# A change to a kernel

A Trainium2 kernel in Tile. Each change is traced through the code before it is run; then its result is given, and at the end why.

## The inputs

From the reference program:

~~~python
D_MODEL = 1024
BATCH = 1
SEQ = 512
DEPTH = 2
GRID_W = 64
CTX_LEN = 256
MIX_WIDTH = D_MODEL
RET_WIDTH = MIX_WIDTH // 2
POOL_WIDTH = MIX_WIDTH - RET_WIDTH
RET_HEADS = 4
RET_HEAD_DIM = RET_WIDTH // RET_HEADS
RET_CHUNK = 128
POOL_WINDOWS = (2, 4, 8, 16)
POOL_GROUPS = len(POOL_WINDOWS)
POOL_GROUP_DIM = POOL_WIDTH // POOL_GROUPS
IN_PROJ_WIDTH = 4 * RET_WIDTH + POOL_WIDTH
IN_PROJ_SPLITS = (RET_WIDTH, 2 * RET_WIDTH, 3 * RET_WIDTH, 4 * RET_WIDTH)
N_GROUPS = 4
EXPERTS_PER_GROUP = 8
N_EXPERTS = N_GROUPS * EXPERTS_PER_GROUP
TOP_K = 2
EXPERT_FF = D_MODEL // 2
MOE_BLOCK = 128
ROPE_BASE = 10000.0
NORM_EPS = 1e-6
kernel_name = "hybrid_retention_pool_hmoe_dit"
_drawn_inputs = setup_inputs
def setup_inputs(seed: int = 0) -> dict:
    key = jax.random.key(seed)
    ks = jax.random.split(key, 24)
    f32 = jnp.float32
    def nrm(k, shape, scale):
        return jax.random.normal(k, shape, f32) * scale
    gamma0 = 1.0 - 2.0 ** (-5.0 - np.arange(RET_HEADS, dtype=np.float32))
    logit0 = jnp.asarray(np.log(gamma0 / (1.0 - gamma0)), f32)
    return {
        "x": nrm(ks[0], (BATCH, SEQ, D_MODEL), 1.0),
        "c": nrm(ks[1], (BATCH, D_MODEL), 1.0),
        "ctx": nrm(ks[2], (BATCH, CTX_LEN, D_MODEL), 1.0),
        "c_ctx": nrm(ks[3], (D_MODEL,), 1.0),
        "ada_w": nrm(ks[4], (DEPTH, D_MODEL, 6 * D_MODEL), 0.5 * D_MODEL ** -0.5),
        "ada_b": nrm(ks[5], (DEPTH, 6 * D_MODEL), 0.02),
        "norm1_g": 1.0 + nrm(ks[6], (DEPTH, D_MODEL), 0.1),
        "w_in": nrm(ks[7], (DEPTH, D_MODEL, IN_PROJ_WIDTH), D_MODEL ** -0.5),
        "decay_fwd": logit0[None, :] + nrm(ks[8], (DEPTH, RET_HEADS), 0.05),
        "decay_bwd": logit0[None, :] + nrm(ks[9], (DEPTH, RET_HEADS), 0.05),
        "pool_w": nrm(ks[10], (DEPTH, POOL_GROUPS, POOL_GROUP_DIM, POOL_GROUP_DIM), POOL_GROUP_DIM ** -0.5),
        "pool_scale": 1.0 + nrm(ks[11], (DEPTH, POOL_WIDTH), 0.1),
        "w_out": nrm(ks[12], (DEPTH, MIX_WIDTH, D_MODEL), MIX_WIDTH ** -0.5),
        "norm2_g": 1.0 + nrm(ks[13], (DEPTH, D_MODEL), 0.1),
        "router_g_w": nrm(ks[14], (DEPTH, D_MODEL, N_GROUPS), D_MODEL ** -0.5),
        "router_g_b": nrm(ks[15], (DEPTH, N_GROUPS), 0.01),
        "router_e_w": nrm(ks[16], (DEPTH, D_MODEL, N_EXPERTS), D_MODEL ** -0.5),
        "router_e_b": nrm(ks[17], (DEPTH, N_EXPERTS), 0.01),
        "exp_w_gate": nrm(ks[18], (DEPTH, N_EXPERTS, D_MODEL, EXPERT_FF), D_MODEL ** -0.5),
        "exp_w_up": nrm(ks[19], (DEPTH, N_EXPERTS, D_MODEL, EXPERT_FF), D_MODEL ** -0.5),
        "exp_w_down": nrm(ks[20], (DEPTH, N_EXPERTS, EXPERT_FF, D_MODEL), EXPERT_FF ** -0.5),
        "final_norm_g": 1.0 + nrm(ks[21], (D_MODEL,), 0.1),
    }
def setup_inputs(seed=0):
    import zlib
    import numpy as np
    out = dict(_drawn_inputs(seed))
    spreads = {}
    factors = {'router_g_b': 32.017, 'router_e_b': 6.64}
    for name, (base, spread) in spreads.items():
        noise = np.random.default_rng([zlib.crc32(name.encode()), seed]).standard_normal(out[name].shape)
        drawn = base * np.exp(spread * noise) if base else spread * noise
        out[name] = __import__('jax').numpy.asarray(drawn.astype(out[name].dtype))
    for name, factor in factors.items():
        out[name] = (out[name] * factor).astype(out[name].dtype)
    return out
~~~

## The kernel

This version passes the check below. Parts that the changes do not touch are left out, as marked.

~~~python
import math
from contextlib import ExitStack
import concourse.bass as bass
import concourse.tile as tile
from concourse import mybir
from concourse._compat import with_exitstack
F32 = mybir.dt.float32
F16 = mybir.dt.float16
BF16 = mybir.dt.bfloat16
I32 = mybir.dt.int32
AF = mybir.ActivationFunctionType
ALU = mybir.AluOpType
AX = mybir.AxisListType
ET = mybir.EngineType
D = 1024
NLAT = 512
NCTX = 256
DEPTH = 2
H = 4
KC = 8
NE = 32
FF = 512
CAP = 96
WS = 64.0
IWS = 1.0 / WS
VS = 1024.0
# ... lines 27 to 39 stand in the diff
    pd = ctx.enter_context(tc.tile_pool(name="d", bufs=1, space=bass.MemoryType.DRAM))
# ... lines 41 to 46 stand in the diff
        return ps_.tile(shape, dt, name=name, tag="S")
    def P(shape, name="pt"):
        return pp.tile(shape, F32, name=name, tag="P")
    V, A, Q, T = nc.vector, nc.scalar, nc.gpsimd, nc.tensor
    modr = [pd.tile([4, 2, D], F32, name=f"modr{l}") for l in range(DEPTH)]
    xs = [pd.tile([6 * 128, D], F32, name=f"xs{l}") for l in range(DEPTH)]
    items = []
    def ada_item(l, s, c):
        return ("ada", l, s, c), a["ada_w"][l, :, s * 2048:(s + 1) * 2048].rearrange(
            "(p c) f -> p c f", c=KC)[:, c, :], [128, 2048]
# ... lines 57 to 59 left out
    def wout_item(l, n, hf):
        return ("wout", l, n, hf), a["w_out"][l, hf * 512:(hf + 1) * 512, n * 512:(n + 1) * 512].rearrange(
            "(c p) f -> p c f", p=128), [128, 4, 512]
    def exp_item(l, e, m, hf):
        if m < 2:
            src = a[("exp_w_gate", "exp_w_up")[m]][l, e, hf * 512:(hf + 1) * 512, :].rearrange(
                "(c p) f -> p c f", p=128)
            return ("exp", l, e, m, hf), src, [128, 4, 512]
# ... lines 68 to 83 stand in the diff
        if l:
            items += [ada_item(*q) for q in ada_pre]
        for n in range(20):
            mi, sub = divmod(n, 4)
            if sub < 2 and mi < 4:
                items.append(win_item(l, MATS[mi + 1], sub))
            if mi == 4 and sub >= 2:
# ... lines 91 to 103 stand in the diff
    def get(*key):
        assert items[st["ng"]][0] == key, (items[st["ng"]][0], key)
        if key not in raws:
            st["depth"] = max(st["depth"], 1)
            pump()
        t = raws.pop(key)
        st["ng"] += 1
        return t
    cf = pc.tile([128, a["cf"].shape[1]], F32, name="cf")
    cv = pc.tile([128, KC, 2], F32, name="cv")
    sel = pc.tile([128, KC, 32], F32, name="sel")
    x_src = a["x"][0]
    c_src = a["ctx"][0]
    def x_tile_src(i):
        return x_src[i * 128:(i + 1) * 128, :] if i < 4 else c_src[(i - 4) * 128:(i - 3) * 128, :]
    nc.sync.dma_start(out=cv, in_=a["cvec"])
    xt = []
    for j in range(3):
        t = G([128, 2, D], F32, "x")
        for i2 in range(2):
# ... lines 124 to 131 stand in the diff
        nonlocal o_
        r = cf[:, o_:o_ + n]
        o_ += n
# ... lines 135 to 145 stand in the diff
    par = pc.tile([128, a["par"].shape[1]], F32, name="par")
    nc.scalar.dma_start(out=par, in_=a["par"])
    rw = par[:, 0:2 * KC * 36].rearrange("p (l c n) -> p l c n", l=2, c=KC)
    rb = par[:, 576:576 + 72].rearrange("p (l n) -> p l n", l=2)
    psc = par[:, 648:656].rearrange("p (l g) -> p l g", l=2)
    dec = par[:, 656:672]
    V.memset(sel, 0.0)
# ... lines 153 to 172 stand in the diff
    V.tensor_scalar(u, dec, -1.0, None, op0=ALU.mult)
    V.tensor_tensor(u, u, dec, op=ALU.max)
    A.activation(u, u, AF.Exp, scale=-1.0)
    V.tensor_scalar(z, u, 2.0, None, op0=ALU.add)
    V.reciprocal(z, z)
    V.tensor_tensor(z, z, u, op=ALU.mult)
    V.tensor_tensor(z2, z, z, op=ALU.mult)
    V.memset(acc, 1.0 / 19.0)
    for n in range(17, 0, -2):
        V.tensor_tensor(acc, acc, z2, op=ALU.mult)
        V.tensor_scalar(acc, acc, 1.0 / n, None, op0=ALU.add)
    V.tensor_tensor(acc, acc, z, op=ALU.mult)
    V.tensor_scalar(lg, dec, 0.0, None, op0=ALU.min)
# ... lines 186 to 195 stand in the diff
    def ada_chunk(l, s, c):
        if c == 0:
            bt = W([128, 512], F32, "adab")
            nc.sync.dma_start(out=bt, in_=a["adab"][l, s])
            gt = W([128, 512], F32, "adag")
            nc.sync.dma_start(out=gt, in_=a["gm"][l, s])
            adaps[l, s] = (P([128, 512], "adap"), bt, gt)
        raw = get("ada", l, s, c)
        pt, bt, gt = adaps[l, s]
# ... lines 205 to 211 left out
        V.tensor_tensor(bt, pt, bt, op=ALU.add)
# ... lines 213 to 215 left out
        else:
            for j in range(4):
                sec = 2 * (s - 1) + j // 2
                nc.sync.dma_start(out=modr[l][sec, :, (j % 2) * 512:(j % 2 + 1) * 512],
                                  in_=bt[32 * j:32 * j + 2, :])
    def ada_columns():
        while ada_late:
            l, bt = ada_late.pop()
            for j in range(4):
                tp = P([128, 4, 32], "abp")
                for m in range(4):
# ... lines 227 to 234 stand in the diff
        sq = W([128, D], BF16, "sqj")
        ss = S([128, 1], F32, "ss")
        A.activation(sq, xin, AF.Square, accum_out=ss)
        V.tensor_scalar(ss, ss, 1.0 / D, EPS, op0=ALU.mult, op1=ALU.add)
        Q.tensor_tensor(ss, ss, mhalf[:, 0:1], op=ALU.pow)
        return ss
    def conv_half(t, hi, lo):
        A.activation(hi, t, AF.Copy, scale=WS)
        V.scalar_tensor_tensor(lo, t, WS, hi, op0=ALU.mult, op1=ALU.subtract)
# ... lines 244 to 247 left out
        hi, lo = convs[kind, l, g]
# ... lines 249 to 252 left out
        T.matmul(o, lhsT=lh, rhs=rh, start=first, stop=False)
        T.matmul(o, lhsT=lh, rhs=rl, start=False, stop=False)
        T.matmul(o, lhsT=ll, rhs=rh, start=False, stop=last)
    def split(hi, lo, src, eng=None):
        A.activation(hi, src, AF.Copy)
        (eng or V).tensor_tensor(lo, src, hi, op=ALU.subtract)
# ... lines 259 to 263 left out
        for v, t0, nt in SEGS:
# ... lines 265 to 276 left out
    def mod_flush(keep=0):
# ... lines 278 to 283 left out
        sc = abT[l][:, 8 + c, v:v + 1]
        sh = abT[l][:, c, v:v + 1]
        hi = hTh[:, c, :] if v == 0 else hTc[:, 0, c, :]
        lo = hTl[:, c, :] if v == 0 else hTc[:, 1, c, :]
# ... lines 288 to 298 left out
        for v, t0, nt in SEGS:
# ... lines 300 to 311 left out
    def proj_T(hT, wt, col, do_ctx=True, do_lat=True):
        hTh, hTl, hTc = hT
        hi, lo = wt
        sl = slice(col * 128, (col + 1) * 128)
        pl = pcx = None
        if do_lat:
            pl = P([128, 512], "pjl")
            for c in range(KC):
                mm3(pl, hi[:, c, sl], lo[:, c, sl], hTh[:, c, :], hTl[:, c, :], c == 0, c == KC - 1)
        if do_ctx:
            pcx = P([128, 512], "pjc")[:, 0:256]
            for c in range(KC):
                mm3(pcx, hi[:, c, sl], lo[:, c, sl], hTc[:, 0, c, :], hTc[:, 1, c, :], c == 0, c == KC - 1)
        return pl, pcx
    def proj_v(hT, wt, vt):
        hTh, hTl, hTc = hT
        hi, lo = wt
        sl = slice(256, 384)
        for t0, nt in ((0, 4), (4, 2)):
            pv = P([128, 4, 128], "pjv")
            for i in range(nt):
                for c in range(KC):
                    if t0 == 0:
                        ah, al = hTh[:, c, i * 128:(i + 1) * 128], hTl[:, c, i * 128:(i + 1) * 128]
                    else:
# ... lines 337 to 421 stand in the diff
            streams.append((544, 256, pcx, 512))
            Q.memset(p0[:, 520:544], 0.0)
            Q.memset(p0[:, 800:808], 0.0)
        else:
# ... lines 426 to 439 stand in the diff
    def pool_back(l, g, pf, mix, pwt):
        w = WINS[g]
        cur, p0, streams = pf
        for o, n, _, t0 in streams:
            hw = w // 2
            V.tensor_tensor(cur[:, o:o + hw], cur[:, o:o + hw], edge[:, g, 0:hw], op=ALU.mult)
# ... lines 446 to 450 left out
        for o, n, _, t0 in streams:
# ... lines 452 to 457 left out
    def mixer(l, hT, ctx_out):
        mix = (G([128, KC, 512], F16, "mixh"), G([128, KC, 512], F16, "mixl"),
# ... lines 460 to 463 left out
        def sub_work():
            n = next(steps)
            mi, sub = divmod(n, 4)
            if sub < 2 and mi < 4:
                conv_w("win", l, MATS[mi + 1], sub)
            if mi == 4 and sub >= 2:
# ... lines 470 to 484 stand in the diff
            pl, pcx = proj_T(hT, wt, g, do_ctx=ctx_out)
            fr = pool_front(l, g, pl, pcx)
            sub_work()
# ... lines 488 to 537 stand in the diff
        rt = Route(l, nt)
        h2 = []
        rows = []
        h2f_t = {}
        hb_t = {}
        pys = {}
        XS = {}
        def y_mm(i, n, chunks, last):
            hi, lo = wts[n]
            if (i, n) not in pys:
                pys[i, n] = [P([128, 512], "py"), 0]
            pyt, k = pys[i, n]
            for c in chunks:
                if i < 4:
                    ah, al = mh[:, c, i * 128:(i + 1) * 128], ml[:, c, i * 128:(i + 1) * 128]
                else:
                    ah, al = (mc[:, q, c, (i - 4) * 128:(i - 3) * 128] for q in range(2))
# ... lines 555 to 583 stand in the diff
            for q in range(2):
# ... lines 585 to 591 stand in the diff
            hb_t[i] = hbs
        def rt_mm(i):
            hbs = hb_t.pop(i)
            pr = P([128, 512], "prl")
            for c in range(KC):
                T.matmul(pr[:, 0:36], lhsT=hbs[c // 4][:, (c % 4) * 128:(c % 4 + 1) * 128], rhs=rw[:, l, c, :],
# ... lines 598 to 646 stand in the diff
    class Route:
        def __init__(self, l, nt):
            self.nt = nt
            self.tmp = G([128, nt, 220], F32, "rtmp")
            self.L = self.tmp[:, :, 0:36]
            self.oh = W([128, nt, 32], F16, "roh")
# ... lines 653 to 725 left out
        def overflow(self):
            nt = self.nt
            cnt = P([128, 512], "cnt")[:, 0:32]
            for j in range(nt):
                T.matmul(cnt, lhsT=ones16, rhs=self.oh[:, j, :], start=(j == 0), stop=(j == nt - 1))
            ov = self.ov
            nb, cu, cv_ = ov[:, 0], ov[:, 1], ov[:, 2]
            V.tensor_copy(cv_, cnt)
            V.tensor_scalar(nb, cv_, float(CAP), None, op0=ALU.is_gt)
            m = 2
            while m * CAP < nt * 128:
                V.scalar_tensor_tensor(nb, cv_, float(m * CAP), nb, op0=ALU.is_gt, op1=ALU.add)
                m += 1
            src, dst = nb, cu
            for k_ in (1, 2, 4, 8, 16):
                V.tensor_copy(dst[:, 0:k_], src[:, 0:k_])
                V.tensor_tensor(dst[:, k_:], src[:, k_:], src[:, 0:32 - k_], op=ALU.add)
                src, dst = dst, (cv_ if dst is cu else cu)
            self.nb, self.cum = nb, src
            V.tensor_copy(self.novi, src[0:1, 31:32])
# ... lines 746 to 749 left out
        xh = W([128, KC, CAP], F16, "xh")
# ... lines 751 to 768 left out
        sv = S([128, 8], F32, "sv")
        si = S([128, 1], I32, "si")
# ... lines 771 to 780 left out
        hi, lo = w
        xh, xl = xe
# ... lines 783 to 788 left out
        A.activation(sg, pg_, AF.Silu, scale=IWS)
        return sg
    def act_up(pu, sg):
        V.scalar_tensor_tensor(sg, pu, IWS, sg, op0=ALU.mult, op1=ALU.mult)
        at = W([128, 2, 4, CAP], F16, "at")
# ... lines 794 to 796 left out
    def down(w, at, sv, yt):
        hi, lo = w
        for n in range(2):
            pt = P([128, 512], "pdn")
# ... lines 801 to 803 left out
            A.activation(yt[0:CAP, n * 512:(n + 1) * 512], pt[0:CAP, :], AF.Copy, scale=sv[0:CAP, 1:2])
    def gate_rows(yg, sv, g2r, nv):
        if nv == 1:
            return [g2r[0:CAP, 0, n * 512:(n + 1) * 512] for n in range(2)]
        gs = []
        for n in range(2):
# ... lines 810 to 817 stand in the diff
    def scatter(l, yg, si, gs, eng):
        yt = yg[:, 0, :]
        for n in range(2):
            yn = yt[0:CAP, n * 512:(n + 1) * 512]
            eng.tensor_tensor(yn, yn, gs[n], op=ALU.mult)
        Q.indirect_dma_start(
# ... lines 824 to 826 left out
    def conv_e(l, e, m, hf):
        if hf == 0:
            shp = [128, KC, 512] if m < 2 else [128, 4, 1024]
            convs[l, e, m] = (G(shp, F16, "whi"), G(shp, F16, "wlo"))
        hi, lo = convs[l, e, m]
        t = get("exp", l, e, m, hf)
        k_ = 4 if m < 2 else 2
        conv_half(t, hi[:, k_ * hf:k_ * hf + k_, :], lo[:, k_ * hf:k_ * hf + k_, :])
        pump()
    def moe(l, h2, rt, nt):
        nv = 2 if nt > 4 else 1
        posm, v4 = rt.posm, rt.v4
        pes = {}
        def prep(e):
            pe = W([128, nt, CAP], F16, "pe")
            make_sel(pe, posm[:, :, e:e + 1], nt)
            pes[e] = pe
        def front_x(e):
            return gather(h2, pes[e], nt)
# ... lines 846 to 891 stand in the diff
        bc = pc.tile([128, 6], F32, name=f"bc{l}")
        eix = pc.tile([1, 1], I32, name=f"eix{l}")
        V.memset(bc[:, 0:1], -1.0)
        with tc.If(nov > 0):
            with tc.For_i(0, nov) as _i:
                V.tensor_scalar(bc[:, 0:1], bc[:, 0:1], 1.0, None, op0=ALU.add)
# ... lines 898 to 912 left out
                pb = W([128, nt, 1], F32, "pb2")
# ... lines 914 to 916 left out
                for q in range(4):
                    V.tensor_tensor(pm, v4[:, :, :, q], eqb, op=ALU.mult)
                    vf = W([128, nt], F32, "vf2")
                    V.tensor_reduce(vf, pm, axis=AX.X, op=ALU.add)
                    V.tensor_copy(vb[:, :, q], vf)
                pe = W([128, nt, CAP], F16, "pe")
                make_sel(pe, pb, nt)
# ... lines 924 to 930 stand in the diff
                    nm = ("exp_w_gate", "exp_w_up", "exp_w_down")[m]
                    rr, k_ = (512, 4) if m < 2 else (256, 2)
                    for hf in range(2):
                        raw = rawb.rearrange("p (c n) -> p c n", c=k_)
                        nc.sync.dma_start(out=raw, in_=a[nm][l, bass.ds(ev, 1), hf * rr:(hf + 1) * rr, :].rearrange(
# ... lines 936 to 944 left out
                yg = G([128, 2, D], F32, "ye")
                gs = gate_rows(yg, sv, g2r, nv)
                down(ws[2], at, sv, yg[:, 0, :])
                scatter(l, yg, si, gs, V)
# ... lines 949 to 961 stand in the diff
        if c % 4 == 3:
            conv_w("win", 0, 4, c // 4)
# ... lines 964 to 973 stand in the diff
        t = G([128, 2, D], F32, "x")
        for i2 in range(2):
            i = 2 * j + i2
            (nc.sync if i2 else nc.scalar).dma_start(out=t[:, i2, :], in_=xs[0][i * 128:(i + 1) * 128, :])
        xt.append(t)
    conv_w("win", 1, 4, 0)
    conv_w("win", 1, 4, 1)
    for q in ada_pre:
        ada_chunk(*q)
# ... lines 983 to 992 stand in the diff
    for i in range(4):
        xx = G([128, D], F32, "xf")
        (nc.sync if i % 2 else nc.scalar).dma_start(out=xx, in_=xs[1][i * 128:(i + 1) * 128, :])
        ss = rms(xx, i)
        V.scalar_tensor_tensor(xx, xx, ss, fg, op0=ALU.mult, op1=ALU.mult)
        (nc.sync if i % 2 else nc.scalar).dma_start(out=out[0, i * 128:(i + 1) * 128, :], in_=xx)
def _constants(np):
    f = np.float32
    p = np.arange(128)
    ident = np.eye(128, dtype=f)
    inv = (f(10000.0) ** (-np.arange(32, dtype=f) / f(32))).astype(f)
    t = np.arange(512)
    rows, cols = (t // 64).astype(f), (t % 64).astype(f)
# ... lines 1006 to 1008 left out
    cos, sin = np.cos(ang).astype(f), np.sin(ang).astype(f)
    sin = sin * np.where(blk % 2 == 0, f(-1), f(1))[:, None]
    edge = np.ones((4, 16), f)
    for g, w in enumerate(WINS):
        h = w // 2
        for i in range(h):
            edge[g, i] = f(w) / f(h + i)
# ... lines 1016 to 1030 stand in the diff
    f = np.float32
    o = {n: g[n] for n in ("x", "ctx", "ada_w", "pool_w", "w_out", "exp_w_gate", "exp_w_up", "exp_w_down")}
    o["cf"] = _constants(np)
    o["cvec"] = np.ascontiguousarray(
        np.stack([g["c"].reshape(128, KC), g["c_ctx"].reshape(128, KC)], axis=2))
    w = g["w_in"].reshape(DEPTH, D, 5, 4, 128)
# ... lines 1037 to 1071 left out
~~~

## The check

Each version is built for the chip and then run in the instruction-level simulator with its race detector on. The run must end, and the outputs must be finite and agree with the reference within bounds. A version can fail by a data race, a semaphore race, a deadlock, NaN or inf, wrong values, a read of memory that it has not written, or a refusal by the build. The simulator fills memory that was never written with NaN and refuses most reads of bytes that still belong to an earlier tile. Tile gives a tile its slot at its first write; tiles of one tag take their slots in the order in which the code first writes them, while other ready work may be reordered; a deadlock over slots is found when the kernel is built.

## Change 1, to the kernel above

~~~diff
--- before.py
+++ after.py
@@ -27,13 +27,15 @@
 EPS = 1e-6
 KSC = 128.0 ** -0.5
 WINS = (2, 4, 8, 16)
-NG_BUFS = 21
-C_LAT = [(0, 512)]
+NG = 14
+NR = 7
+CF0 = 491
 @with_exitstack
 def kernel_body(ctx: ExitStack, tc: tile.TileContext, a: dict, out: bass.AP):
     nc = tc.nc
     pc = ctx.enter_context(tc.tile_pool(name="const", bufs=1))
-    pg = ctx.enter_context(tc.tile_pool(name="g", bufs=NG_BUFS))
+    pg = ctx.enter_context(tc.tile_pool(name="g", bufs=NG))
+    prw = ctx.enter_context(tc.tile_pool(name="r", bufs=NR))
     pw = ctx.enter_context(tc.tile_pool(name="w", bufs=10))
     ps_ = ctx.enter_context(tc.tile_pool(name="s", bufs=4))
     pp = ctx.enter_context(tc.tile_pool(name="p", bufs=8, space=bass.MemoryType.PSUM))
@@ -41,6 +43,8 @@
     ctx.enter_context(tc.manual_schedule())
     def G(shape, dt, name):
         return pg.tile(shape, dt, name=name, tag="G")
+    def R(shape, dt, name):
+        return prw.tile(shape, dt, name=name, tag="R")
     def W(shape, dt, name="wt"):
         return pw.tile(shape, dt, name=name, tag="W")
     def S(shape, dt=F32, name="st"):
@@ -68,16 +72,12 @@
         src = a["exp_w_down"][l, e, hf * 256:(hf + 1) * 256, :].rearrange("(c p) f -> p c f", p=128)
         return ("exp", l, e, m, hf), src, [128, 2, 1024]
     MATS = [4, 0, 1, 2, 3]
-    ada_plan = [[], []]
-    ak = [(0, s, c) for s in (1, 2) for c in range(KC)] + [(1, 0, c) for c in range(KC)]
-    for n in range(20):
-        take = 2 if n < 4 else 1
-        ada_plan[0].append([ak.pop(0) for _ in range(take)])
-    assert not ak
-    ak = [(1, s, c) for s in (1, 2) for c in range(KC)]
-    ada_pre = [ak.pop(0) for _ in range(8)]
-    for n in range(20):
-        ada_plan[1].append([ak.pop(0)] if ak else [])
+    ak = [(0, s, c) for s in (1, 2) for c in range(KC)]
+    ada_plan = [[[ak.pop(0)] if ak else [] for _ in range(20)]]
+    ada_gap = [(1, 0, c) for c in range(KC)]
+    ada_pre = [(1, 1, c) for c in range(KC)]
+    ak = [(1, 2, c) for c in range(KC)]
+    ada_plan.append([[ak.pop(0)] if ak else [] for _ in range(20)])
     items += [ada_item(0, 0, c) for c in range(KC)]
     for l in range(DEPTH):
         items += [win_item(l, 4, 0), win_item(l, 4, 1)]
@@ -91,13 +91,17 @@
                 items.append(wout_item(l, 0, sub - 2))
             items += [ada_item(*q) for q in ada_plan[l][n]]
         items += [wout_item(l, 1, 0), wout_item(l, 1, 1)]
-        items += [exp_item(l, e, m, hf) for e in range(NE) for m in range(3) for hf in range(2)]
+        ex = [exp_item(l, e, m, hf) for e in range(NE) for m in range(3) for hf in range(2)]
+        items += ex[:2]
+        if l == 0:
+            items += [ada_item(*q) for q in ada_gap]
+        items += ex[2:]
     st = {"nl": 0, "ng": 0, "depth": 4}
     raws = {}
     def pump():
         while st["nl"] < len(items) and st["nl"] - st["ng"] < st["depth"]:
             key, src, shape = items[st["nl"]]
-            t = G(shape, F32, "raw")
+            t = R(shape, F32, "raw")
             nc.sync.dma_start(out=t, in_=src)
             raws[key] = t
             st["nl"] += 1
@@ -124,8 +128,8 @@
             (nc.sync if i2 else nc.scalar).dma_start(out=t[:, i2, :], in_=x_tile_src(2 * j + i2))
         xt.append(t)
         if j == 0:
-            nc.scalar.dma_start(out=cf[:, 0:585], in_=a["cf"][:, 0:585])
-    st["depth"] = 8
+            nc.scalar.dma_start(out=cf[:, 0:CF0], in_=a["cf"][:, 0:CF0])
+    st["depth"] = NR
     pump()
     o_ = 0
     def cslice(n):
@@ -135,11 +139,13 @@
         return r
     ident = cslice(128)
     edge = cslice(64).rearrange("p (g e) -> p g e", g=4)
-    iot = cslice(96)
+    iot = cslice(128)
     iot32 = cslice(32)
     tokv = cslice(6)
     oneadd = cslice(3)
-    dtab_f = cslice(256)
+    pcol = cslice(2)
+    dtab = cslice(128)
+    assert o_ == CF0
     cosT = cslice(512)
     sinT = cslice(512)
     assert o_ == a["cf"].shape[1]
@@ -153,20 +159,16 @@
     A.activation(sel[:, :, 0:2], cv, AF.Silu)
     ones_c = pc.tile([128, 1], F32, name="ones_c")
     V.memset(ones_c, 1.0 / 128.0)
-    mhalf = pc.tile([128, 4], F32, name="mhalf")
+    mhalf = pc.tile([128, 8], F32, name="mhalf")
     V.memset(mhalf, -0.5)
     ones16 = pc.tile([128, 128], F16, name="ones16")
     V.memset(ones16, 1.0)
     tri16 = pc.tile([128, 128], F16, name="tri16")
     dpos = pc.tile([128, 128], F32, name="dpos")
     dneg = pc.tile([128, 128], F32, name="dneg")
-    V.tensor_scalar(tri16, dtab_f[:, 128:256], 0.0, None, op0=ALU.is_gt)
-    V.tensor_scalar(dpos, dtab_f[:, 128:256], 0.0, None, op0=ALU.max)
-    V.tensor_scalar(dneg, dtab_f[:, 128:256], -1.0, 0.0, op0=ALU.mult, op1=ALU.max)
-    dt16 = pc.tile([128, 7, 128], F16, name="dt16")
-    for r in range(7):
-        V.tensor_scalar(dt16[:, r, :], dtab_f[:, 128:256], float((r - 3) * 128), None, op0=ALU.add)
-    dflat = dt16.rearrange("p r n -> p (r n)")
+    V.tensor_scalar(tri16, dtab, 0.0, None, op0=ALU.is_gt)
+    V.tensor_scalar(dpos, dtab, 0.0, None, op0=ALU.max)
+    V.tensor_scalar(dneg, dtab, -1.0, 0.0, op0=ALU.mult, op1=ALU.max)
     lg = pc.tile([128, 16], F32, name="lg")
     lgx = pc.tile([128, 4, 16], F32, name="lgx")
     u, z, z2, acc = (lgx[:, i, :] for i in range(4))
@@ -186,10 +188,14 @@
     V.scalar_tensor_tensor(lg, acc, -2.0, lg, op0=ALU.mult, op1=ALU.add)
     nlg = pc.tile([128, 16], F32, name="nlg")
     V.tensor_scalar(nlg, lg, -1.0, None, op0=ALU.mult)
-    lg256 = pc.tile([128, 16], F32, name="lg256")
-    V.tensor_scalar(lg256, lg, 256.0, None, op0=ALU.mult)
-    lg512 = pc.tile([128, 16], F32, name="lg512")
-    V.tensor_scalar(lg512, lg, 512.0, None, op0=ALU.mult)
+    lg128 = pc.tile([128, 16], F32, name="lg128")
+    V.tensor_scalar(lg128, lg, 128.0, None, op0=ALU.mult)
+    cdec = pc.tile([128, 16], F32, name="cdec")
+    A.activation(cdec, lg128, AF.Exp)
+    kdec = pc.tile([128, 16], F32, name="kdec")
+    for j in range(4):
+        V.tensor_scalar(kdec[:, 4 * j:4 * j + 4], lg[:, 4 * j:4 * j + 4], pcol[:, j % 2:j % 2 + 1], None, op0=ALU.mult)
+    A.activation(kdec, kdec, AF.Exp)
     abT = [pc.tile([128, 16, 2], F32, name=f"abT{l}") for l in range(DEPTH)]
     adaps = {}
     ada_late = []
@@ -227,8 +233,8 @@
                     T.transpose(tp[:, m, :], bt[32 * j:32 * j + 32, m * 128:(m + 1) * 128],
                                 ident[32 * j:32 * j + 32, 32 * j:32 * j + 32])
                 V.tensor_copy(abT[l][:, 4 * j:4 * j + 4, :], tp[:, :, 0:2])
-    def mod_rows(l, sec, nv=2):
-        t = G([128, nv, D], F32, "modrow")
+    def mod_rows(l, sec, nv=2, tmp_=True):
+        t = (R if tmp_ else G)([128, nv, D], F32, "modrow")
         nc.scalar.dma_start(out=t, in_=modr[l][sec, 0:nv].unsqueeze(0).to_broadcast([128, nv, D]))
         return t
     def rms(xin, i):
@@ -337,85 +343,130 @@
                         ah, al = hTc[:, 0, c, i * 128:(i + 1) * 128], hTc[:, 1, c, i * 128:(i + 1) * 128]
                     mm3(pv[:, i, :], ah, al, hi[:, c, sl], lo[:, c, sl], c == 0, c == KC - 1)
             A.activation(vt[:, t0:t0 + nt, :], pv[:, 0:nt, :], AF.Copy, scale=IWS)
-    def rope_out(pl, pcx, dst):
+    def rope_out(pl, pcx, dst, sc):
         if pl is not None:
             sw = W([128, 512], F32, "sw")
             for b in range(4):
-                A.activation(sw[32 * (b ^ 1):32 * (b ^ 1) + 32, :], pl[32 * b:32 * b + 32, :], AF.Copy, scale=IWS)
-            V.scalar_tensor_tensor(dst[:, 0:512], pl, IWS, cosT, op0=ALU.mult, op1=ALU.mult)
+                A.activation(sw[32 * (b ^ 1):32 * (b ^ 1) + 32, :], pl[32 * b:32 * b + 32, :], AF.Copy, scale=sc)
+            V.scalar_tensor_tensor(dst[:, 0:512], pl, sc, cosT, op0=ALU.mult, op1=ALU.mult)
             Q.tensor_tensor(sw, sw, sinT, op=ALU.mult)
             Q.tensor_tensor(dst[:, 0:512], dst[:, 0:512], sw, op=ALU.add)
         if pcx is not None:
-            A.activation(dst[:, 512:768], pcx, AF.Copy, scale=IWS)
-    def strips(l, h):
-        kf = l * 8 + h
-        kb = l * 8 + 4 + h
-        t = G([128, 896 + 640], F32, "strip")
-        F, Gs = t[:, 0:896], t[:, 896:1536]
-        A.activation(F[:, 0:384], dflat[:, 0:384], AF.Exp, scale=nlg[:, kb:kb + 1])
-        A.activation(F[:, 512:896], dflat[:, 512:896], AF.Exp, scale=lg[:, kf:kf + 1])
-        dg = W([128, 128], F32, "dg")
-        V.tensor_scalar(dg, dpos, lg[:, kf:kf + 1], None, op0=ALU.mult)
-        V.scalar_tensor_tensor(dg, dneg, lg[:, kb:kb + 1], dg, op0=ALU.mult, op1=ALU.add)
-        A.activation(F[:, 384:512], dg, AF.Exp)
-        V.tensor_tensor(F[:, 384:512], F[:, 384:512], ident, op=ALU.add)
-        A.activation(Gs, dflat[:, 256:896], AF.Exp, scale=lg[:, kf:kf + 1], bias=lg256[:, kf:kf + 1])
-        for m0, n in ((0, 512), (512, 128)):
-            g2 = W([128, 512], F32, "g2")
-            A.activation(g2[:, :n], dflat[:, 256 + m0:256 + m0 + n], AF.Exp, scale=nlg[:, kb:kb + 1],
-                         bias=lg512[:, kb:kb + 1])
-            Q.tensor_tensor(Gs[:, m0:m0 + n], Gs[:, m0:m0 + n], g2[:, :n], op=ALU.add)
-        return F, Gs
+            A.activation(dst[:, 512:768], pcx, AF.Copy, scale=sc)
     def mix_dst(mix, ch, t0, n):
         mh, ml, mc = mix
         if t0 == 0:
             return mh[:, ch, :], ml[:, ch, :]
         return mc[:, 0, ch, :], mc[:, 1, ch, :]
+    def r3(x):
+        return x.rearrange("p (t d) -> p t d", d=128)
+    def ret_tables(l, h):
+        kf, kb = l * 8 + h, l * 8 + 4 + h
+        t = W([128, 3, 128], F32, "dtb")
+        dm, qf, qb = t[:, 0], t[:, 1], t[:, 2]
+        V.tensor_scalar(dm, dpos, lg[:, kf:kf + 1], None, op0=ALU.mult)
+        V.scalar_tensor_tensor(dm, dneg, lg[:, kb:kb + 1], dm, op0=ALU.mult, op1=ALU.add)
+        A.activation(dm, dm, AF.Exp)
+        A.activation(qf, iot, AF.Exp, scale=lg[:, kf:kf + 1], bias=lg[:, kf:kf + 1])
+        A.activation(qb, iot, AF.Exp, scale=nlg[:, kb:kb + 1], bias=lg128[:, kb:kb + 1])
+        V.tensor_tensor(dm, dm, ident, op=ALU.add)
+        return t
+    def ret_k(job):
+        l, h, kt = job["l"], job["h"], job["kt"]
+        kf, kb = l * 8 + h, l * 8 + 4 + h
+        rt1 = job["rt1"] = R([128, 2, 768], F32, "kfb")
+        for t0, nt in ((0, 4), (4, 2)):
+            pk = P([128, 512], "pk")
+            for i in range(nt):
+                T.transpose(pk[:, i * 128:(i + 1) * 128], kt[:, (t0 + i) * 128:(t0 + i + 1) * 128], ident)
+            sl, n = slice(t0 * 128, (t0 + nt) * 128), nt * 128
+            A.activation(rt1[:, 0, sl], pk[:, :n], AF.Copy, scale=kdec[:, kf:kf + 1])
+            V.tensor_scalar(rt1[:, 1, sl], pk[:, :n], kdec[:, kb:kb + 1], None, op0=ALU.mult)
+    def ret_kv(job):
+        l, h, vt, rt1, co = job["l"], job["h"], job["vt"], job["rt1"], job["ctx_out"]
+        kf, kb = l * 8 + h, l * 8 + 4 + h
+        f, b = r3(rt1[:, 0, :]), r3(rt1[:, 1, :])
+        sg_ = job["st"] = R([128, 10, 128], F32, "state")
+        pA, pB, pC = P([128, 4, 128], "pkv"), P([128, 4, 128], "pkv"), P([128, 4, 128], "pkv")
+        for dst, k_, t in ((pA[:, 0], f, 4), (pA[:, 1], b, 5), (pA[:, 2], f, 5), (pA[:, 3], b, 4),
+                           (pB[:, 0], f, 0), (pC[:, 0], b, 3), (pB[:, 1], f, 1), (pC[:, 1], b, 2),
+                           (pB[:, 2], f, 2), (pC[:, 2], b, 1)):
+            T.matmul(dst, lhsT=k_[:, t, :], rhs=vt[:, t, :], start=True, stop=True)
+        V.tensor_copy(sg_[:, 0:2], pA[:, 0:2])
+        add = [(pA[:, 2], pA[:, 3])] + [(pB[:, i], pC[:, i]) for i in range(3)]
+        for k_, (af, ab) in enumerate(add):
+            V.scalar_tensor_tensor(sg_[:, 2 * k_ + 2], sg_[:, 2 * k_], cdec[:, kf:kf + 1], af,
+                                   op0=ALU.mult, op1=ALU.add)
+            V.scalar_tensor_tensor(sg_[:, 2 * k_ + 3], sg_[:, 2 * k_ + 1], cdec[:, kb:kb + 1], ab,
+                                   op0=ALU.mult, op1=ALU.add)
     def ret_scores(job):
-        qt, kt, vt, gt, i0, n, lst = job["qt"], job["kt"], job["vt"], job["gt"], job["i0"], job["n"], job["lst"]
-        po = P([128, 512], "po")
-        pend = []
-        def flush(keep):
-            while len(pend) > keep:
-                idx, jt, sw = pend.pop(0)
-                T.matmul(po[:, :n], lhsT=vt[:, jt, :], rhs=sw[:, :n], start=(idx == 0),
-                         stop=(idx == len(lst) - 1))
-        for idx, (jt, strip) in enumerate(lst):
-            pst = P([128, 512], "pS")
-            T.matmul(pst[:, :n], lhsT=kt[:, jt * 128:(jt + 1) * 128], rhs=qt[:, i0:i0 + n], start=True, stop=True)
-            sw = W([128, 512], F32, "sw2")
-            V.scalar_tensor_tensor(sw[:, :n], pst[:, :n], KSC, strip, op0=ALU.mult, op1=ALU.mult)
-            pend.append((idx, jt, sw))
-            flush(2)
-        flush(0)
-        sq = W([128, 512], F32, "osq")
-        A.activation(sq[:, :n], po[:, :n], AF.Square)
-        og = W([128, 512], F32, "og")
-        V.tensor_tensor(og[:, :n], po[:, :n], gt[:, i0:i0 + n], op=ALU.mult)
-        job["sq"], job["og"] = sq, og
+        qt, kt, rt1 = job["qt"], job["kt"], job["rt1"]
+        dtb = job["dtb"]
+        job["sw"] = []
+        for t0, nt in job["segs"]:
+            pst = P([128, 4, 128], "pS")
+            for i in range(nt):
+                sl = slice((t0 + i) * 128, (t0 + i + 1) * 128)
+                T.matmul(pst[:, i, :], lhsT=kt[:, sl], rhs=qt[:, sl], start=True, stop=True)
+            sw = W([128, 4, 128], F32, "sw2")
+            V.tensor_tensor(sw[:, 0:nt], pst[:, 0:nt], dtb[:, 0:1].to_broadcast([128, nt, 128]), op=ALU.mult)
+            job["sw"].append(sw)
+        for d, t0, nt in ((0, 0, 4), (1, 0, 4), (0, 5, 1), (1, 4, 1)):
+            if t0 >= 4 and len(job["segs"]) < 2:
+                continue
+            sl = slice(t0 * 128, (t0 + nt) * 128)
+            Q.tensor_tensor(r3(rt1[:, d, sl]), r3(qt[:, sl]), dtb[:, 1 + d:2 + d].to_broadcast([128, nt, 128]),
+                            op=ALU.mult)
+    def ret_o(job):
+        vt, gt, rt1, sg_ = job["vt"], job["gt"], job["rt1"], job["st"]
+        job["sq"], job["og"] = [], []
+        for (t0, nt), sw in zip(job["segs"], job["sw"]):
+            po = P([128, 512], "po")
+            for i in range(nt):
+                t = t0 + i
+                sl = slice(t * 128, (t + 1) * 128)
+                if t < 4:
+                    terms = [(0, 2 + 2 * t), (1, 9 - 2 * t)]
+                else:
+                    terms = [(0, 0)] if t == 5 else [(1, 1)]
+                o = po[:, i * 128:(i + 1) * 128]
+                T.matmul(o, lhsT=vt[:, t, :], rhs=sw[:, i, :], start=True, stop=False)
+                for q, (d, k_) in enumerate(terms):
+                    T.matmul(o, lhsT=sg_[:, k_, :], rhs=rt1[:, d, sl], start=False, stop=(q == len(terms) - 1))
+            n = nt * 128
+            sq = W([128, 512], F32, "osq")
+            A.activation(sq[:, :n], po[:, :n], AF.Square)
+            og = W([128, 512], F32, "og")
+            V.tensor_tensor(og[:, :n], po[:, :n], gt[:, t0 * 128:t0 * 128 + n], op=ALU.mult)
+            job["sq"].append(sq)
+            job["og"].append(og)
     def ret_mean(job):
-        nb_ = job["n"] // 128
-        sq = job["sq"]
+        job["rs"] = []
         pm = P([128, 512], "pm")
-        for i in range(nb_):
-            T.matmul(pm[:, i:i + 1], lhsT=sq[:, i * 128:(i + 1) * 128], rhs=ones_c, start=True, stop=True)
-        rs = S([128, 4], F32, "rs4")
-        V.tensor_scalar(rs[:, :nb_], pm[:, :nb_], EPS, None, op0=ALU.add)
-        Q.tensor_tensor(rs[:, :nb_], rs[:, :nb_], mhalf[:, :nb_], op=ALU.pow)
+        for (t0, nt), sq in zip(job["segs"], job["sq"]):
+            for i in range(nt):
+                T.matmul(pm[:, t0 + i:t0 + i + 1], lhsT=sq[:, i * 128:(i + 1) * 128], rhs=ones_c,
+                         start=True, stop=True)
+        nt = sum(n for _, n in job["segs"])
+        rs = S([128, 6], F32, "rs4")
+        V.tensor_scalar(rs[:, :nt], pm[:, :nt], EPS, None, op0=ALU.add)
+        Q.tensor_tensor(rs[:, :nt], rs[:, :nt], mhalf[:, :nt], op=ALU.pow)
         job["rs"] = rs
     def ret_out(job):
-        n, og, rs = job["n"], job["og"], job["rs"]
-        pr = P([128, 512], "prs")
-        for i in range(n // 128):
-            T.transpose(pr[:, i * 128:(i + 1) * 128], rs[:, i:i + 1].to_broadcast([128, 128]), ident)
-        V.tensor_tensor(og[:, :n], pr[:, :n], og[:, :n], op=ALU.mult)
-        hi, lo = mix_dst(job["mix"], job["h"], job["i0"], n)
-        split(hi, lo, og[:, :n], Q)
+        rs = job["rs"]
+        for (t0, nt), og in zip(job["segs"], job["og"]):
+            pr = P([128, 512], "prs")
+            for i in range(nt):
+                T.transpose(pr[:, i * 128:(i + 1) * 128], rs[:, t0 + i:t0 + i + 1].to_broadcast([128, 128]), ident)
+            n = nt * 128
+            V.tensor_tensor(og[:, :n], pr[:, :n], og[:, :n], op=ALU.mult)
+            hi, lo = mix_dst(job["mix"], job["h"], t0 * 128, n)
+            split(hi, lo, og[:, :n], Q)
     def pool_front(l, g, pl, pcx):
         w = WINS[g]
         nt = 808 if pcx is not None else 528
         pb = G([128, 2, 808], F32, "pb")
-        p0, s1, s2 = G([128, 808], F32, "p0"), pb[:, 0, :], pb[:, 1, :]
+        p0, s1, s2 = R([128, 808], F32, "p0"), pb[:, 0, :], pb[:, 1, :]
         streams = [(8, 512, pl, 0)]
         Q.memset(p0[:, 0:8], 0.0)
         if pcx is not None:
@@ -426,14 +477,14 @@
             Q.memset(p0[:, 520:528], 0.0)
         for o, n, src, _ in streams:
             A.activation(p0[:, o:o + n], src, AF.Copy, scale=IWS)
-        Q.tensor_tensor(s1[:, 1:nt], p0[:, 0:nt - 1], p0[:, 1:nt], op=ALU.add)
+        V.tensor_tensor(s1[:, 1:nt], p0[:, 0:nt - 1], p0[:, 1:nt], op=ALU.add)
         cur, oth = s1, s2
         lo_, hi_ = 1, nt
         k_ = 2
         while k_ < w:
             d = k_ // 2
             lo_, hi_ = lo_ + d, hi_ - d
-            Q.tensor_tensor(oth[:, lo_:hi_], cur[:, lo_ - d:hi_ - d], cur[:, lo_ + d:hi_ + d], op=ALU.add)
+            V.tensor_tensor(oth[:, lo_:hi_], cur[:, lo_ - d:hi_ - d], cur[:, lo_ + d:hi_ + d], op=ALU.add)
             cur, oth = oth, cur
             k_ *= 2
         return cur, p0, streams
@@ -470,15 +521,6 @@
                 conv_w("wout", l, 0, sub - 2)
             for q in ada_plan[l][n]:
                 ada_chunk(*q)
-        def ret_jobs(h, qk, vg, strip):
-            F, Gs = strip
-            base = dict(qt=qk[0], kt=qk[1], vt=vg[0], gt=vg[1], mix=mix, h=h)
-            js = [dict(base, i0=0, n=512, lst=[(jt, F[:, 384 - 128 * jt:896 - 128 * jt]) for jt in range(4)] +
-                       [(4 + t, Gs[:, 128 - 128 * t:640 - 128 * t]) for t in range(2)])]
-            if ctx_out:
-                js.append(dict(base, i0=512, n=256,
-                               lst=[(4 + t, F[:, 384 - 128 * t:640 - 128 * t]) for t in range(2)]))
-            return js
         wt = convs.pop(("win", l, 4))
         backs = []
         for g in range(4):
@@ -488,50 +530,46 @@
             backs.append((l, g, fr, mix, pwt))
             if len(backs) > 2:
                 pool_back(*backs.pop(0))
-        jobs = []
-        late = []
+        segs = ((0, 4), (4, 2)) if ctx_out else ((0, 4),)
+        job = None
         for h in range(H):
             wt = convs.pop(("win", l, h))
             qkt = G([128, 2, 768], F32, "qk")
             vgt = G([128, 2, 768], F32, "vg")
             qt, kt = qkt[:, 0, :], qkt[:, 1, :]
-            vt, gt = vgt[:, 0, :].rearrange("p (t d) -> p t d", t=6), vgt[:, 1, :]
-            pl, pcx = proj_T(hT, wt, 0, do_ctx=ctx_out)
-            if jobs:
-                ret_scores(jobs[0])
-            rope_out(pl, pcx, qt)
-            if late:
-                ret_out(late.pop())
+            vt, gt = r3(vgt[:, 0, :]), vgt[:, 1, :]
+            prev = job
+            job = dict(l=l, h=h, qt=qt, kt=kt, vt=vt, gt=gt, mix=mix, segs=segs, ctx_out=ctx_out)
+            pl, pcx = proj_T(hT, wt, 1)
+            if prev:
+                ret_o(prev)
+            rope_out(pl, pcx, kt, IWS * KSC)
             sub_work()
             if backs:
                 pool_back(*backs.pop(0))
-            pl, pcx = proj_T(hT, wt, 1)
-            if jobs and ctx_out:
-                ret_scores(jobs[1])
-            rope_out(pl, pcx, kt)
-            if jobs:
-                ret_mean(jobs[0])
-            sub_work()
-            proj_v(hT, wt, vt)
-            strip = strips(l, h)
-            if jobs:
-                ret_out(jobs[0])
-            if jobs and ctx_out:
-                ret_mean(jobs[1])
-                late.append(jobs[1])
+            pl, pcx = proj_T(hT, wt, 0, do_ctx=ctx_out)
+            if prev:
+                ret_mean(prev)
+            rope_out(pl, pcx, qt, IWS)
+            ret_k(job)
+            job["dtb"] = ret_tables(l, h)
             sub_work()
             if backs:
                 pool_back(*backs.pop(0))
+            proj_v(hT, wt, vt)
+            if prev:
+                ret_out(prev)
+            sub_work()
             pl, pcx = proj_T(hT, wt, 3, do_ctx=ctx_out)
+            ret_kv(job)
+            ret_scores(job)
             A.activation(gt[:, 0:512], pl, AF.Silu, scale=IWS)
             if ctx_out:
                 A.activation(gt[:, 512:768], pcx, AF.Silu, scale=IWS)
             ada_columns()
             sub_work()
-            jobs = ret_jobs(h, (qt, kt), (vt, gt), strip)
-        jobs += late
-        return mix, jobs
-    def out_and_route(l, mix, jobs, nt):
+        return mix, job
+    def out_and_route(l, mix, job, nt):
         mh, ml, mc = mix
         nv = 2 if nt > 4 else 1
         wts = [convs.pop(("wout", l, 0))]
@@ -555,29 +593,34 @@
                 k += 1
                 mm3(pyt, ah, al, hi[:, c, :], lo[:, c, :], k == 1, k == KC)
             pys[i, n][1] = k
-        def load_x(i):
+        def load_x(j):
             xx = G([128, 2, D], F32, "xr")
-            nc.scalar.dma_start(out=xx[:, 0, :],
-                                in_=x_tile_src(i) if l == 0 else xs[0][i * 128:(i + 1) * 128, :])
-            XS[i] = xx
+            src = (x_src, c_src)[j // 2][(j % 2) * 256:(j % 2) * 256 + 256, :] if l == 0 else \
+                xs[0][j * 256:(j + 1) * 256, :]
+            nc.scalar.dma_start(out=xx, in_=src.rearrange("(t p) d -> p t d", p=128))
+            XS[j] = xx
         def resid(i, n, eng):
             v = 0 if i < 4 else 1
             pyt = pys.pop((i, n))[0]
-            xx = XS[i][:, 0, :]
+            xx = XS[i // 2][:, i % 2, :]
             tmp = W([128, 512], F32, "ytmp")
             V.tensor_tensor(tmp, pyt, rows[0][:, v, n * 512:(n + 1) * 512], op=ALU.mult)
             eng.tensor_tensor(xx[:, n * 512:(n + 1) * 512], xx[:, n * 512:(n + 1) * 512], tmp, op=ALU.add)
         def norm2(i):
             v = 0 if i < 4 else 1
-            xh = XS.pop(i)
-            xx, h2f = xh[:, 0, :], xh[:, 1, :]
+            xx = XS[i // 2][:, i % 2, :]
             ss = rms(xx, i)
             nc.sync.dma_start(out=xs[l][i * 128:(i + 1) * 128, :], in_=xx)
-            V.scalar_tensor_tensor(h2f, xx, ss, rows[2][:, v, :], op0=ALU.mult, op1=ALU.mult)
-            V.tensor_tensor(h2f, h2f, rows[1][:, v, :], op=ALU.add)
             ht = h2[i // 2]
-            split(ht[:, 0, i % 2, :], ht[:, 1, i % 2, :], h2f, Q)
-            h2f_t[i] = h2f
+            hs = []
+            for n in range(2):
+                sl = slice(n * 512, (n + 1) * 512)
+                hf_ = W([128, 512], F32, "h2f")
+                V.scalar_tensor_tensor(hf_, xx[:, sl], ss, rows[2][:, v, sl], op0=ALU.mult, op1=ALU.mult)
+                V.tensor_tensor(hf_, hf_, rows[1][:, v, sl], op=ALU.add)
+                split(ht[:, 0, i % 2, sl], ht[:, 1, i % 2, sl], hf_, Q)
+                hs.append(hf_)
+            h2f_t[i] = hs
         def rt_tr(i):
             h2f = h2f_t.pop(i)
             hbs = []
@@ -585,7 +628,7 @@
                 pt = P([128, 4, 128], "h2p")
                 for m in range(4):
                     c = 4 * q + m
-                    T.transpose(pt[:, m, :], h2f[:, c * 128:(c + 1) * 128], ident)
+                    T.transpose(pt[:, m, :], h2f[q][:, m * 128:(m + 1) * 128], ident)
                 hb = W([128, 512], F32, "h2T")
                 (A.copy if q else V.tensor_copy)(hb, pt.rearrange("p m n -> p (m n)"))
                 hbs.append(hb)
@@ -598,49 +641,44 @@
                          start=(c == 0), stop=(c == KC - 1))
             V.tensor_tensor(rt.L[:, i, :], pr[:, 0:36], rb[:, l, :], op=ALU.add)
         first = [4, 5, 6, 7, 0, 1, 2]
-        load_x(0)
         rows.append(mod_rows(l, 0, nv))
-        ret_scores(jobs[0])
-        if len(jobs) > 1:
-            ret_out(jobs[2])
-            ret_scores(jobs[1])
+        for j in range(nt // 2):
+            load_x(j)
+        ret_o(job)
+        y_mm(0, 0, first, False)
+        ret_mean(job)
+        ada_columns()
         conv_w("wout", l, 1, 0)
-        y_mm(0, 0, first, False)
-        ada_columns()
-        ret_mean(jobs[0])
-        if len(jobs) > 1:
-            ret_mean(jobs[1])
+        y_mm(1, 0, first, False)
+        ret_out(job)
         conv_w("wout", l, 1, 1)
         wts.append(convs.pop(("wout", l, 1)))
+        y_mm(2, 0, first, False)
         rows.append(mod_rows(l, 1, nv))
         rows.append(mod_rows(l, 2, nv))
         h2 += [G([128, 2, 2, D], F16, f"h2_{j}") for j in range(nt // 2)]
-        y_mm(1, 0, first, False)
-        ret_out(jobs[0])
-        if len(jobs) > 1:
-            ret_out(jobs[1])
-        y_mm(0, 1, first, False)
+        for i in range(nt):
+            y_mm(i, 0, [3] if i < 3 else range(KC), True)
+            resid(i, 0, Q)
+        conv_e(l, 0, 0, 0)
+        conv_e(l, 0, 0, 1)
         for i in range(nt):
             lastt = i == nt - 1
-            if i + 1 < nt:
-                load_x(i + 1)
-            y_mm(i, 0, [3] if i < 2 else range(KC), True)
+            y_mm(i, 1, range(KC), True)
             if i >= 2:
                 rt_mm(i - 2)
             if lastt:
                 rt.batch(0, nt - 2)
-            resid(i, 0, V if lastt else Q)
-            if i == nt - 2:
-                conv_e(l, 0, 0, 0)
-            y_mm(i, 1, [3] if i == 0 else range(KC), True)
-            if i == nt - 2:
-                conv_e(l, 0, 0, 1)
             resid(i, 1, V if lastt else Q)
             if i >= 1:
                 rt_tr(i - 1)
             norm2(i)
         rt_mm(nt - 2)
         rt.positions()
+        if l == 0:
+            for q in ada_gap:
+                ada_chunk(*q)
+            ada_columns()
         rt_tr(nt - 1)
         rt_mm(nt - 1)
         return h2, rt
@@ -810,8 +848,8 @@
             sl = slice(n * 512, (n + 1) * 512)
             gn = yg[0:CAP, 1, sl]
             gc = W([128, 512], F32, "gc")[0:CAP, :]
-            A.activation(gn, g2r[0:CAP, 0, sl], AF.Copy, scale=sv[0:CAP, 4:5])
-            A.activation(gc, g2r[0:CAP, 1, sl], AF.Copy, scale=sv[0:CAP, 5:6])
+            Q.tensor_tensor(gn, g2r[0:CAP, 0, sl], sv[0:CAP, 4:5].to_broadcast([CAP, 512]), op=ALU.mult)
+            Q.tensor_tensor(gc, g2r[0:CAP, 1, sl], sv[0:CAP, 5:6].to_broadcast([CAP, 512]), op=ALU.mult)
             Q.tensor_tensor(gn, gn, gc, op=ALU.add)
             gs.append(gn)
         return gs
@@ -846,46 +884,51 @@
         def front_v(e):
             pe = pes.pop(e)
             return slot_vals(pe, lambda i: v4[:, i, e, :], nt)
-        st["depth"] = 7
+        st["depth"] = NR
         early = rt.late
         rt.batch(nt - 2, nt)
         rt.positions()
         prep(0)
-        conv_e(l, 0, 1, 0)
+        for m in (1, 2):
+            conv_e(l, 0, m, 0)
+            conv_e(l, 0, m, 1)
         xe = front_x(0)
-        conv_e(l, 0, 1, 1)
         rt.values(early)
         rt.values(rt.late)
-        sv, si = front_v(0)
-        rt.overflow()
-        g2r = mod_rows(l, 3, nv)
+        g2r = mod_rows(l, 3, nv, False)
+        sv = None
         for e in range(NE):
             nx = e + 1 < NE
             if not nx:
-                st["depth"] = 6
+                st["depth"] = NR - 1
             if nx:
                 prep(e + 1)
+            yg = G([128, 2, D], F32, "ye")
+            if sv is not None:
+                gs = gate_rows(yg, sv, g2r, nv)
             pgt = P([128, 4, CAP], "pgate")
             gate_up(convs.pop((l, e, 0)), xe, pgt)
-            conv_e(l, e, 2, 0)
-            conv_e(l, e, 2, 1)
             sg = act_gate(pgt)
             if nx:
                 conv_e(l, e + 1, 0, 0)
+                conv_e(l, e + 1, 0, 1)
             put = P([128, 4, CAP], "pup")
             gate_up(convs.pop((l, e, 1)), xe, put)
             at = act_up(put, sg)
+            if sv is None:
+                sv, si = front_v(e)
+                rt.overflow()
+                gs = gate_rows(yg, sv, g2r, nv)
             if nx:
-                conv_e(l, e + 1, 0, 1)
+                conv_e(l, e + 1, 1, 0)
                 xe = front_x(e + 1)
-                conv_e(l, e + 1, 1, 0)
-            yg = G([128, 2, D], F32, "ye")
-            gs = gate_rows(yg, sv, g2r, nv)
+                conv_e(l, e + 1, 1, 1)
             down(convs.pop((l, e, 2)), at, sv, yg[:, 0, :])
             scatter(l, yg, si, gs, Q if nx else V)
             if nx:
                 sv, si = front_v(e + 1)
-                conv_e(l, e + 1, 1, 1)
+                conv_e(l, e + 1, 2, 0)
+                conv_e(l, e + 1, 2, 1)
         _, vals = nc.values_load_multi_w_load_instructions(
             rt.novi[0:1, 0:1], engines=mybir.ALL_ENGINES, min_val=0, max_val=16)
         nov = vals[0]
@@ -924,7 +967,7 @@
                 xe = gather(h2, pe, nt)
                 sv, si = slot_vals(pe, lambda i: vb[:, i, :], nt)
                 ws = []
-                rawb = G([128, 2048], F32, "raw")
+                rawb = R([128, 2048], F32, "raw")
                 for m in range(3):
                     shp = [128, KC, 512] if m < 2 else [128, 4, 1024]
                     hi, lo = G(shp, F16, "whi"), G(shp, F16, "wlo")
@@ -949,13 +992,13 @@
     rev32 = pc.tile([128, 32], F32, name="rev32")
     V.tensor_scalar(rev32, iot32, -1.0, 32.0, op0=ALU.mult, op1=ALU.add)
     iot1 = pc.tile([128, CAP], F16, name="iot1")
-    V.tensor_scalar(iot1, iot, 1.0, None, op0=ALU.add)
+    V.tensor_scalar(iot1, iot[:, 0:CAP], 1.0, None, op0=ALU.add)
     norm_in_place(xt)
     xT = x_transpose(xt)
     for c in range(KC):
         ada_chunk(0, 0, c)
     ada_columns()
-    nc.scalar.dma_start(out=cf[:, 585:1609], in_=a["cf"][:, 585:1609])
+    nc.scalar.dma_start(out=cf[:, CF0:], in_=a["cf"][:, CF0:])
     hT = alloc_hT()
     for c in range(KC):
         modulate(0, hT, xT[0, c], 0, c, True)
@@ -964,10 +1007,9 @@
     for c in range(KC):
         modulate(0, hT, xT[1, c], 1, c, True)
     mod_flush()
-    st["depth"] = 6
-    mix, jobs = mixer(0, hT, True)
     st["depth"] = 4
-    h2, rt = out_and_route(0, mix, jobs, 6)
+    mix, job = mixer(0, hT, True)
+    h2, rt = out_and_route(0, mix, job, 6)
     moe(0, h2, rt, 6)
     xt = []
     for j in range(3):
@@ -983,10 +1025,9 @@
     norm_in_place(xt)
     hT = alloc_hT()
     x_transpose_mod(1, xt, hT)
-    st["depth"] = 6
-    mix, jobs = mixer(1, hT, False)
     st["depth"] = 4
-    h2, rt = out_and_route(1, mix, jobs, 4)
+    mix, job = mixer(1, hT, False)
+    h2, rt = out_and_route(1, mix, job, 4)
     moe(1, h2, rt, 4)
     fg = G([128, D], F32, "fg")
     nc.scalar.dma_start(out=fg, in_=a["fng"].unsqueeze(0).to_broadcast([128, D]))
@@ -1016,15 +1057,16 @@
         for i in range(1, h):
             edge[g, 16 - i] = f(w) / f(h + i)
     edge = np.broadcast_to(edge.reshape(1, 64), (128, 64))
-    iot = np.broadcast_to(np.arange(96, dtype=f)[None], (128, 96))
+    iot = np.broadcast_to(np.arange(128, dtype=f)[None], (128, 128))
     iot32 = np.broadcast_to(np.arange(32, dtype=f)[None], (128, 32))
     tokv = (np.arange(6)[None, :] * 128 + p[:, None] + 1).astype(f)
     oneadd = np.zeros((128, 3), f)
     q = p // 32
     oneadd[:, 0] = (q >= 2)
     oneadd[:, 2] = (q < 2)
-    dt = (np.arange(256)[None, :] - p[:, None] - 128).astype(f)
-    return np.concatenate([ident, edge, iot, iot32, tokv, oneadd, dt, cos, sin], axis=1).astype(f)
+    pcol = np.stack([127 - p, p], axis=1).astype(f)
+    dt = (np.arange(128)[None, :] - p[:, None]).astype(f)
+    return np.concatenate([ident, edge, iot, iot32, tokv, oneadd, pcol, dt, cos, sin], axis=1).astype(f)
 def _arrays(inputs):
     import numpy as np
     g = {k: np.ascontiguousarray(v) for k, v in inputs.items()}
~~~

### Trace

1. Hunks in order.
- Constants: `NG = 14`, `NR = 7`, `CF0 = 491`. Pool "g" drops from 21 to 14 buffers and a new pool "r" has 7; helper `R`.
- `ada_plan`/`items`: layer 1 section 0 moves to `ada_gap`, after `ex[:2]`.
- `raw`, most `modrow`, `p0`, `rawb` move to tag R.
- `cf`: `iot` 128 wide, `pcol`, `dtab`; `dt16` is removed; `lg128`, `cdec`, `kdec` are added.
- Retention: strips are replaced by chunk states (`ret_tables`, `ret_k`, `ret_kv`, `ret_scores`, `ret_o`).
- Pool adds move from Q to V.
- `out_and_route`: x loaded in pairs, `h2f` in W halves, n=0 loop before n=1 loop.
- `gate_rows` on Q; `moe` loop reordered; depths changed; host constants.

2. Constant layout. 128+64+128+32+6+3+2+128 = 491, so `assert o_ == CF0` holds. The host concatenation has the same order, and the tail adds cos and sin, 512 each. `dtab` and `pcol` lie in the first DMA, ahead of their readers. SBUF: 14+7 slots of 8 KiB equal the former 21; no R tile exceeds 8192 bytes (`kfb` 6144, `state` 5120, `p0` 3232). The const pool loses `dt16` and shrinks. No space fault.

3. Item order against `get`'s assert. Layer 0 plan: 16 chunks at n=0..15. `ex[:2]` is (0,0,0) and (0,0,1), consumed by the two `conv_e` calls between the n loops. Then `ada_gap` is consumed after `rt.positions()`, then m=1,2 at the start of `moe`. In the loop, e+1 is taken m0, m1, m2, both halves each. Layer 1 has `win 4`, `ada_pre` (1,1), then the plan (1,2). All match. `abT[1]` is filled by `ada_columns()` in the gap, before layer 1's modulation. `modr` sections 0..3 are all written before `mod_rows` reads them.

4. Retention arithmetic. `kdec` for j even uses 127-p, for j odd p; `kf=l*8+h` falls in even blocks, `kb` in odd. Forward: (127-p)+(n+1) = 128+n-p. Backward: p+(128-n). `dm` is the exponential of the in-chunk distances plus `ident`, as before. The scale KSC now rides on `kt`.
States: `sg_[0]` = f(4), `sg_[2]` = c·sg0+f(5), `sg_[4]` adds f(0), `sg_[8]` adds f(2). `sg_[1]` = b(5), `sg_[3]` adds b(4), `sg_[5]` adds b(3), `sg_[9]` adds b(1). Latent t reads 2+2t and 9-2t: t=0 gives 2 and 9, t=3 gives 8 and 3. Context t=5 reads sg0, t=4 reads sg1. This equals the old strip offsets (256 forward, 512 backward).

5. Does `rt1` mix keys and queries? `ret_kv` reads the key values and is emitted before `ret_scores` overwrites them. Query writes cover d=0,1 for tiles 0..3, d=0 tile 5 and d=1 tile 4, exactly what `ret_o` reads. With `ctx_out` false, the `continue` drops context and `segs` has one entry. `qt`'s context part is then unread. Tile orders the write after the reads.

6. Operand legality. `ret_kv`'s `scalar_tensor_tensor` takes one PSUM tensor (`af`/`ab`) and one SBUF tensor; `sw` and `og` likewise. Each Q operand (`qt`, `dtb`, `rt1`, `g2r`, `sv`) is SBUF, as the Trainium skill's PSUM page demands for GpSimd. Each new matmul group in `po` opens and closes before the next one starts in that bank, so the page's warning about a second `first_mm` clearing an open group does not apply. `pA`, `pB`, `pC`, `pm` hold single matmuls.

7. PSUM buffers, 8. End of a head: `pjl`, `pjc` 2, `pkv` 3, `pS` 2, `adap` 1 = 8, with `pkv` freed by V anyway. In `ret_o` at the next head: 2+2+1. It fits.

8. G buffers, 14. Mixer at g=2: hT 3, win4 2, pb 3, win0 2, mix 3 = 13. Head 0 after sub_work: hT 3, mix 3, win0 2, win1 2, pb 2, qk 1 = 13. `out_and_route`, second loop: mix 3, wout1 2, x 3, expert 2, h2 3, rtmp 1 = 14 even without counting the release of x tiles. Slots go at first write, so h2 arrives during that loop, after wout0 is spent. `moe`: h2 3, rtmp 1, g2r 1, expert halves 6, ye 2 = 13. Overflow: 3+1+6+1 = 11. It fits.

9. R buffers, 7, steady state. Depth 4 raws plus three `p0` = 7 at g=2 and g=3; heads: 4 + `kfb` + `state` + at most one `p0` at `ret_k` = 6. `out_and_route`: 4+kfb+state+row0 = 7; rows 1 and 2 come after `ret_o`: 4+3. Overflow: depth `NR - 1` leaves a slot for `rawb`. Layer 1 entry: at most 6 raws plus the first `p0` = 7.

10. R at layer 0's entry. Depth is 7 through `conv_w("win", 0, 4, c // 4)`, and only then 4. If `conv_w` ends with a pump (its body is left out), 7 raws are outstanding when `pool_front` wants `p0`. Does anything free a raw without `p0`? The list is win(0,0,0), ada(0,1,0), win(0,0,1), ada(0,1,1), ada(0,1,2), ada(0,1,3), win(0,1,0). The conversion of win(0,0,0) needs new weight tiles, likely G (the layer's `conv_w` allocation is left out), whose first write follows `pb`, and `pb` needs `p0`: no help.
The `ada(0,1,0)` raw is different. Its consumer fills `adap`, a P tile, and its side loads are W tiles; `pool_front` has no P or W tile, and that work on the TensorEngine comes right after the g=0 projection with nothing there waiting on `p0`. No raw DMA is pumped in between, as 6 ≥ 4. So that slot can be released and `p0` served. Afterwards 5 raws and two `p0` = 7 at g=1, then 4+3. The place closes if slots are granted as ready work frees them; it would be a cycle only if the grant must precede all later code. The lines 205 to 211 that read the raw are left out.

11. W, 10 buffers. At `ret_o`: sw2 2, osq 2, og 2, ada 2, rope `sw` 1 = 9. In `out_and_route`: `h2f` 2, `hb` 2 to 4, `sqj`, `ytmp` and Route tiles stay near 8. `rt_tr(i-1)` comes before `norm2(i)`, so halves do not pile up. `mhalf` has 8 columns for the 6 used.

12. `moe`: for e=0 `sv` is produced after `act_up`, and `gs` before `scatter`; for later e `gs` uses the previous trip's `sv`, which belongs to e. With nv=1 `ye` is first written by `down`. `g2r` in G keeps R free for depth 7.

13. Weighing. Values, order and operands agree. The riskiest new access is the first `p0` in R at layer 0, closed by the `ada(0,1,0)` slot that TensorE work releases independently; a deadlock there is possible but not shown. The forecast is a pass.

Verdict before the run: it passes the check (chance of passing: 66 in 100).

### Result

The version deadlocked.

~~~text
DeadlockException: Deadlock detected!
Tile raw_16490 (needed by I-16307, BassTileConditionalBlock from kernel.py::938) is waiting for a slot of tag 'R' of pool 'r' (bufs=7); all of that tag's slots are held by raw_15645, raw_15766, raw_15770, raw_15877, raw_15987, raw_16042, raw_16046.
If the tiles on a line above must be live at the same time, raise bufs= for their tag or give some of them another tag.
  line 1110, in kernel: with tile.TileContext(nc) as tc:
~~~

## Trying a fix

The message says that `rawb`, created as `raw` in the overflow block, finds all seven R slots held by prefetched `raw` tiles. This is layer 0, since no items follow layer 1's experts. The change now converts all six halves of expert e+1 in trip e, so trip 30 takes the last expert item while the depth is still `NR`, and `pump` refills to seven. `if not nx:` lowers the depth to six in trip 31, where no `get` occurs any more: a lower depth stops loads but frees nothing. The seven tiles hold layer 1 items whose consumers follow the conditional block. The moved `conv_e` calls for m=2 set this off. One slot must be free before the block, so the lower depth must begin in trip 30, before its conversions; this keeps seven loads ahead elsewhere.

~~~diff
--- before.py
+++ after.py
@@ -900,5 +900,5 @@
         for e in range(NE):
             nx = e + 1 < NE
-            if not nx:
+            if e + 2 >= NE:
                 st["depth"] = NR - 1
             if nx:
~~~

Trip 30 starts with seven raws. Its first `get` leaves six and the pump adds none; the other five are replaced one for one, so six stay and `rawb` is the seventh. The overflow block needs about 11 of 14 G slots. Layer 1 then enters its mixer with six raws plus the first `p0`, and falls to four afterwards. Layer 1's smaller counts resemble those layer 0 got past. A hidden slot cycle or race later remains the main risk. Chance of passing: 82 in 100.

The patched version passed the check.

The run confirms that one R slot stays free for `rawb`; the patched version was not run on a chip. The patch cures the fault for the check and gives up the seventh load ahead in trip 30. Two phrases overstate: "must begin in trip 30, before its conversions" (any point before the last `conv_e` there, or an earlier trip, also serves) and "seven loads ahead elsewhere" (the mixers run at depth 4).

## Why change 1 failed

A limit on outstanding loads frees a slot only through a `get` that still follows it: `pump()` merely stops adding, and a tile keeps its slot until its last use. This is the code's slot arithmetic together with Tile's slot allocation. Before the change the last trip still ran `conv_e(l, e, 2, 0)` and `conv_e(l, e, 2, 1)` under the lowered depth, and `rawb` drew from the shared G slots.

On a chip. The build stops while the instructions are being ordered, so no program exists and nothing reaches a chip.

The trace in hindsight. Step 9 went wrong: "Overflow: depth `NR - 1` leaves a slot for `rawb`." It took the lowered limit for a freed slot and never asked which `get` follows the assignment. Its sum for the heads is also loosely written: the terms it lists, 4 + `kfb` + `state` + one `p0`, would make 7. At `ret_k` of head 0 the count is 4 + `kfb` + one `p0` = 6, because the code first writes `state` in `ret_kv`, after the last `pool_back`; either sum fits the seven slots.

The printed loop was enough to see the fault: with `nx` false, all `conv_e` calls are skipped. The diff also prints the removal of the two `conv_e` calls that used to follow the lowered depth.

Step 10's possible deadlock over the first `p0` at layer 0 is no fault: the patched version has the same lines there and builds. Step 13 consequently named the wrong place as the riskiest access. The item order of step 3 was right and was enough to name the holders.

To carry over. When a change moves the consumers of a prefetch queue to an earlier loop trip, recount the outstanding loads after the last consumer: lowering the depth limit frees a slot only if a `get` still follows it before the block that needs the slot.
